# A change to a kernel

A Trainium2 kernel in Tile. Each change is traced through the code before it is run; then its result is given, and at the end why.

## The inputs

From the reference program:

~~~python
D_MODEL = 1024
BATCH = 1
SEQ = 1024
DEPTH = 1
N_MIXERS = 3
EPS = 1e-6
ATTN_GROUPS = ((128, 1), (512, 4), (2048, 16))
ATTN_N_GROUPS = len(ATTN_GROUPS)
ATTN_HEADS_PER_GROUP = 8
ATTN_HEAD_DIM = 64
ATTN_BLOCK = 128
ATTN_GROUP_WIDTH = ATTN_HEADS_PER_GROUP * ATTN_HEAD_DIM
ATTN_IN_WIDTH = ATTN_N_GROUPS * 3 * ATTN_GROUP_WIDTH
CONV_CHANNELS = D_MODEL
CONV_WIDTH = 31
HGRN_EXPAND = 128
HGRN_HEADS = D_MODEL // HGRN_EXPAND
HGRN_KEY_DIM = HGRN_HEADS * HGRN_EXPAND
HGRN_HEAD_V = D_MODEL // HGRN_HEADS
HGRN_VALUE_DIM = HGRN_HEADS * HGRN_HEAD_V
HGRN_CHUNK = 64
FFN_HIDDEN = 2816
FFN_CONV_WIDTH = 3
N_ATTN_LAYERS = len(range(0, DEPTH, N_MIXERS))
N_CONV_LAYERS = len(range(1, DEPTH, N_MIXERS))
N_HGRN_LAYERS = len(range(2, DEPTH, N_MIXERS))
kernel_name = "hybrid_dilated_attn_conformer_hgrn2_trunk"
_drawn_inputs = setup_inputs
def setup_inputs(seed: int = 0) -> dict:
    key = jax.random.key(seed)
    ks = iter(jax.random.split(key, 32))
    D = D_MODEL
    F2 = 2 * FFN_HIDDEN
    def nrm(shape, scale):
        return scale * jax.random.normal(next(ks), shape, jnp.float32)
    def gain(shape):
        return 1.0 + nrm(shape, 0.02)
    return {
        "x": nrm((BATCH, SEQ, D), 1.0),
        "mixer_norm": gain((DEPTH, D)),
        "ffn_norm": gain((DEPTH, D)),
        "attn_w_in": nrm((N_ATTN_LAYERS, D, ATTN_IN_WIDTH), D ** -0.5),
        "attn_q_gain": gain((N_ATTN_LAYERS, ATTN_N_GROUPS, ATTN_HEAD_DIM)),
        "attn_k_gain": gain((N_ATTN_LAYERS, ATTN_N_GROUPS, ATTN_HEAD_DIM)),
        "attn_w_out": nrm((N_ATTN_LAYERS, ATTN_GROUP_WIDTH, D), ATTN_GROUP_WIDTH ** -0.5),
        "conv_w_in": nrm((N_CONV_LAYERS, D, 2 * CONV_CHANNELS), D ** -0.5),
        "conv_b_in": nrm((N_CONV_LAYERS, 2 * CONV_CHANNELS), 0.02),
        "conv_dw_w": nrm((N_CONV_LAYERS, CONV_WIDTH, CONV_CHANNELS), CONV_WIDTH ** -0.5),
        "conv_dw_b": nrm((N_CONV_LAYERS, CONV_CHANNELS), 0.02),
        "conv_ln_g": gain((N_CONV_LAYERS, CONV_CHANNELS)),
        "conv_ln_b": nrm((N_CONV_LAYERS, CONV_CHANNELS), 0.02),
        "conv_w_out": nrm((N_CONV_LAYERS, CONV_CHANNELS, D), CONV_CHANNELS ** -0.5),
        "conv_b_out": nrm((N_CONV_LAYERS, D), 0.02),
        "hgrn_w_in": nrm((N_HGRN_LAYERS, D, 2 * HGRN_KEY_DIM + 2 * HGRN_VALUE_DIM), D ** -0.5),
        "hgrn_lb_logits": nrm((DEPTH, HGRN_KEY_DIM), 1.0),
        "hgrn_norm_g": gain((N_HGRN_LAYERS, HGRN_VALUE_DIM)),
        "hgrn_w_out": nrm((N_HGRN_LAYERS, HGRN_VALUE_DIM, D), HGRN_VALUE_DIM ** -0.5),
        "ffn_w_up": nrm((DEPTH, D, F2), D ** -0.5),
        "ffn_conv_w": nrm((DEPTH, FFN_CONV_WIDTH, F2), FFN_CONV_WIDTH ** -0.5),
        "ffn_conv_b": nrm((DEPTH, F2), 0.02),
        "ffn_w_down": nrm((DEPTH, FFN_HIDDEN, D), FFN_HIDDEN ** -0.5),
    }
def setup_inputs(seed=0):
    import zlib
    import numpy as np
    out = dict(_drawn_inputs(seed))
    spreads = {}
    factors = {'mixer_norm': 8.0,
     'ffn_norm': 3.78,
     'attn_q_gain': 8.0,
     'attn_k_gain': 8.0,
     'ffn_conv_b': 3.773}
    for name, (base, spread) in spreads.items():
        noise = np.random.default_rng([zlib.crc32(name.encode()), seed]).standard_normal(out[name].shape)
        drawn = base * np.exp(spread * noise) if base else spread * noise
        out[name] = __import__('jax').numpy.asarray(drawn.astype(out[name].dtype))
    for name, factor in factors.items():
        out[name] = (out[name] * factor).astype(out[name].dtype)
    return out
~~~

## The kernel

This version passes the check below.

~~~python
from contextlib import ExitStack
import concourse.bass as bass
import concourse.tile as tile
from concourse import mybir
from concourse.masks import make_identity
from concourse._compat import with_exitstack
F32 = mybir.dt.float32
F32R = mybir.dt.float32r
I32 = mybir.dt.int32
AF = mybir.ActivationFunctionType
ALU = mybir.AluOpType
AX = mybir.AxisListType
PSUM = bass.MemoryType.PSUM
DRAM = bass.MemoryType.DRAM
P = 128
S = 1024
D = 1024
KT = D // P
NH = 8
DH = 64
GW = NH * DH
DIL = (1, 4, 16)
F = 2816
NF = F // P
EPS = 1e-6
NEG = -1e30
WA = 12
WB = 12
LA = 2
T0 = 4
T = [-.55, 1.1, 1.2, 2.7, 3.05, 5.05, 6.5, 7.5, 7.6, 8.5, 9.5, 8.6]
@with_exitstack
def trunk(ctx: ExitStack, tc: tile.TileContext, x, mixer_norm, ffn_norm, w_in, q_gain, k_gain,
          w_out, w_up, conv_w, conv_b, w_down, out):
    nc = tc.nc
    const = ctx.enter_context(tc.tile_pool(name="const", bufs=1))
    hh = const.tile([P, KT, S], F32R, name="hh")
    hl = const.tile([P, KT, S], F32R, name="hl")
    ident = const.tile([P, P], F32, name="ident")
    make_identity(nc, ident)
    gbc = const.tile([P, D], F32, name="gbc")
    half = const.tile([P, 8], F32, name="half")
    nc.gpsimd.memset(half, -0.5)
    mask = const.tile([P, 2, P], F32, name="mask")
    nc.gpsimd.memset(mask, 0.0)
    nc.gpsimd.affine_select(out=mask[:, 0], in_=mask[:, 0], compare_op=ALU.is_ge, fill=NEG, base=0,
                            pattern=[[1, P]], channel_multiplier=-1)
    nc.gpsimd.affine_select(out=mask[:, 1], in_=mask[:, 1], compare_op=ALU.is_ge, fill=NEG, base=0,
                            pattern=[[-1, P]], channel_multiplier=1)
    mask2 = const.tile([P, P], F32, name="mask2")
    par = const.tile([P, P], I32, name="par")
    nc.gpsimd.iota(par, pattern=[[1, P]], base=0, channel_multiplier=1)
    nc.vector.tensor_scalar(par, par, 1, None, op0=ALU.bitwise_and)
    nc.vector.tensor_scalar(mask2, par, NEG, None, op0=ALU.mult)
    nc.gpsimd.affine_select(out=mask2, in_=mask2, compare_op=ALU.is_ge, fill=NEG, base=0,
                            pattern=[[-1, P]], channel_multiplier=1)
    gains = const.tile([P, 6], F32, name="gains")
    cw = const.tile([P, 4, 2 * NF], F32, name="cw")
    grow = const.tile([6, P], F32, name="grow")
    dram = ctx.enter_context(tc.tile_pool(name="dram", bufs=1, space=DRAM))
    ud = {(g, hf): dram.tile([S, 264], F32, name=f"ud{g}{hf}") for g in range(3) for hf in range(2)}
    od = dram.tile([S, GW], F32, name="od")
    small = ctx.enter_context(tc.tile_pool(name="small", bufs=4))
    def rstd(ss, n, count):
        t = small.tile([P, 8], F32, name="ms")
        r = small.tile([P, 8], F32, name="rs")
        nc.gpsimd.tensor_scalar(t[:, :n], ss, 1.0 / count, EPS, op0=ALU.mult, op1=ALU.add)
        nc.gpsimd.tensor_tensor(r[:, :n], t[:, :n], half[:, :n], op=ALU.pow)
        return r[:, :n]
    pw = tc.tile_pool(name="pw", bufs=1, side="left", reuse_waits="tile")
    AW = pw.__enter__()
    pa = tc.tile_pool(name="pa", bufs=1, side="right", reuse_waits="tile")
    A = pa.__enter__()
    ppa = tc.tile_pool(name="ppa", bufs=1, space=PSUM, reuse_waits="tile")
    PA = ppa.__enter__()
    class Normed:
        def __init__(self, i, xt):
            self.i, self.xt = i, xt
            self.n = A.tile([P, D], F32, name="xn", tag="sm", bufs=2)
            ss = small.tile([P, 1], F32, name="ss1")
            nc.scalar.activation(self.n, xt, AF.Square, accum_out=ss)
            self.r = rstd(ss, 1, D)
        def scale(self):
            nc.vector.scalar_tensor_tensor(self.n, self.xt, self.r, gbc, op0=ALU.mult, op1=ALU.mult)
        def turn(self, q):
            pt = PA.tile([P, 4, P], F32, name="xT", tag="s", bufs=2)
            for j in range(4):
                kt = 4 * q + j
                nc.tensor.transpose(pt[:, j], self.n[:, kt * P:(kt + 1) * P], ident)
            dst = (slice(None), slice(4 * q, 4 * q + 4), slice(self.i * P, (self.i + 1) * P))
            nc.scalar.copy(hh[dst], pt)
            nc.vector.tensor_sub(hl[dst], pt, hh[dst].bitcast(F32))
    def toks(g, t, c):
        if g == 0:
            return t[..., c * P:(c + 1) * P]
        if g == 1:
            r, b = divmod(c, 2)
            return t[..., b * 512 + r:(b + 1) * 512:4]
        return t[..., c::8]
    def rows(g, t, c):
        if g == 0:
            return t[c * P:(c + 1) * P, :]
        if g == 1:
            r, b = divmod(c, 2)
            return t[b * 512:(b + 1) * 512, :].rearrange("(n r) c -> r n c", r=4)[r]
        return t.rearrange("(n r) c -> r n c", r=8)[c]
    units = [(0, 0), (1, 0), (2, 0), (1, 1), (2, 1), (0, 1)]
    last = {2: 0, 5: 1}
    Ws = {}
    def load_x(i):
        xt = A.tile([P, D], F32, name="xt", tag="wraw", bufs=2)
        nc.sync.dma_start(xt, x[i * P:(i + 1) * P, :])
        return xt
    def load_w(u, kt):
        g, hf = units[u]
        raw = AW.tile([P, 3, 256], F32, name="raw", bufs=3)
        src = w_in[kt * P:(kt + 1) * P, g * 3 * GW:(g + 1) * 3 * GW]
        nc.sync.dma_start(raw, src.rearrange("p (t c) -> p t c", t=3)[:, :, hf * 256:(hf + 1) * 256])
        w = AW.tile([P, 2, 768], F32R, name="w", bufs=WA)
        rv = raw.rearrange("p t c -> p (t c)")
        nc.scalar.copy(w[:, 0], rv)
        (nc.vector if kt % 2 else nc.gpsimd).tensor_sub(w[:, 1], rv, w[:, 0].bitcast(F32))
        Ws[u, kt] = w
    class Block:
        def __init__(self, u, n):
            self.u = u
            self.g, self.hf = units[u]
            self.c = n
            self.has_prev = n > 0 if self.g == 0 else self.g == 1 and n % 2 == 1
            self.prev = None
            self.pT = {}
        def project(self, k):
            if k == 0:
                self.qk = PA.tile([P, 512], F32, name="qk", bufs=2)
            if k == 2:
                self.vp = PA.tile([P, 256], F32, name="vp", bufs=1)
            if k < KT:
                a, b = toks(self.g, hh[:, k], self.c), toks(self.g, hl[:, k], self.c)
                w = Ws[self.u, k]
                nc.tensor.matmul(self.qk, a, w[:, 0, :512], start=k == 0, stop=False)
                nc.tensor.matmul(self.qk, a, w[:, 1, :512], start=False, stop=False)
                nc.tensor.matmul(self.qk, b, w[:, 0, :512], start=False, stop=k == KT - 1)
            k -= 2
            if k >= 0:
                a, b = toks(self.g, hh[:, k], self.c), toks(self.g, hl[:, k], self.c)
                w = Ws[self.u, k]
                nc.tensor.matmul(self.vp, a, w[:, 0, 512:], start=k == 0, stop=False)
                nc.tensor.matmul(self.vp, a, w[:, 1, 512:], start=False, stop=False)
                nc.tensor.matmul(self.vp, b, w[:, 0, 512:], start=False, stop=k == KT - 1)
        def norm(self):
            sq = A.tile([P, 512], F32, name="sq", bufs=1)
            nc.scalar.activation(sq, self.qk, AF.Square)
            ss = small.tile([P, 8], F32, name="ss8")
            nc.vector.tensor_reduce(ss, sq.rearrange("p (h d) -> p h d", d=DH), axis=AX.X, op=ALU.add)
            self.r = rstd(ss, 8, DH)
        def scale(self):
            self.qn = A.tile([P, 8, DH], F32, name="qn", bufs=2)
            nc.vector.tensor_tensor(self.qn, self.qk.rearrange("p (h d) -> p h d", d=DH),
                                    self.r[:, :, None].to_broadcast([P, 8, DH]), op=ALU.mult)
        def values(self):
            self.v = v = A.tile([P, 4, 2, DH], F32R, name="v", bufs=4)
            vv = self.vp.rearrange("p (h d) -> p h d", h=4)
            nc.scalar.copy(v[:, :, 0], vv)
            nc.vector.tensor_sub(v[:, :, 1], vv, v[:, :, 0].bitcast(F32))
        def kept(self):
            self.kT = kT = A.tile([P, 2, 2, 2 * P], F32R, name="kT", bufs=3)
            if self.has_prev:
                for z in range(2):
                    nc.gpsimd.tensor_copy(kT[:, z, :, :P], self.prev.kT[:, z, :, P:])
        def heads_T(self):
            g = self.g
            tr = PA.tile([P, 4, P], F32, name="tr", tag="tr", bufs=2)
            for j in range(4):
                nc.tensor.transpose(tr[:, j], self.qn[:, 2 * j:2 * j + 2], ident)
            self.qT = qT = A.tile([P, 2, 2, P], F32R, name="qT", bufs=2)
            kT = self.kT
            gq, gk = gains[:, g:g + 1], gains[:, 3 + g:4 + g]
            nc.scalar.activation(qT[:, 0], tr[:, 0:2], AF.Copy, scale=gq)
            nc.vector.scalar_tensor_tensor(qT[:, 1], tr[:, 0:2], gq, qT[:, 0].bitcast(F32),
                                           op0=ALU.mult, op1=ALU.subtract)
            kc = kT[:, :, :, P:]
            nc.scalar.activation(kc[:, 0], tr[:, 2:4], AF.Copy, scale=gk)
            nc.vector.scalar_tensor_tensor(kc[:, 1], tr[:, 2:4], gk, kc[:, 0].bitcast(F32),
                                           op0=ALU.mult, op1=ALU.subtract)
        def scores(self):
            g, hf, c = self.g, self.hf, self.c
            self.lo = lo = 0 if self.has_prev else P
            self.nk = 2 if self.has_prev else 1
            sc = [PA.tile([P, 2, 2 * P], F32, name=f"s{e}", tag="s", bufs=2) for e in range(2)]
            for p in range(2):
                for n, (zq, zk) in enumerate(((0, 0), (0, 1), (1, 0))):
                    for e in range(2):
                        hd = slice(e * DH, (e + 1) * DH)
                        nc.tensor.matmul(sc[e][:, p, lo:], self.qT[hd, zq, p], self.kT[hd, zk, p, lo:],
                                         start=n == 0, stop=n == 2)
            if self.u not in last:
                st = A.tile([P, 264], F32, name="ust", bufs=3)
            else:
                self.mt = A.tile([P, 3, 264], F32, name="mt", bufs=2)
                for z, gg in enumerate([gg for gg in range(3) if gg != g]):
                    nc.sync.dma_start(self.mt[:, z], rows(g, ud[gg, hf], c))
                st = self.mt[:, 2]
            self.st = st
            self.sm = sm = A.tile([P, 4, 2 * P], F32, name="sm", tag="sm", bufs=2)
            m = mask.rearrange("p a b -> p (a b)")[:, lo:] if g < 2 else mask2
            for h in range(4):
                p, e = divmod(h, 2)
                nc.vector.tensor_tensor_reduce(
                    out=sm[:, h, lo:], in0=sc[e][:, p, lo:], in1=m, op0=ALU.add, op1=ALU.min,
                    scale=-1.0, scalar=3e38, accum_out=st[:, 256 + h:257 + h])
                nc.scalar.activation(sm[:, h, lo:], sm[:, h, lo:], AF.Exp, scale=-1.0,
                                     bias=st[:, 256 + h:257 + h], accum_out=st[:, 260 + h:261 + h])
        def weights_T(self, p):
            lo, nk = self.lo, self.nk
            pt = PA.tile([P, 2, nk, P], F32, name="pt", tag="tr", bufs=2)
            for e in range(2):
                for j in range(nk):
                    nc.tensor.transpose(pt[:, e, j], self.sm[:, 2 * p + e, lo + j * P:lo + (j + 1) * P],
                                        ident)
            self.pT[p] = pT = A.tile([P, 2, 2, nk, P], F32R, name="pT", tag="pt", bufs=2)
            nc.scalar.copy(pT[:, 0], pt)
            nc.vector.tensor_sub(pT[:, 1], pt, pT[:, 0].bitcast(F32))
        def attend(self, p):
            g, hf, c = self.g, self.hf, self.c
            nk, pT, st = self.nk, self.pT[p], self.st
            vs = (self.prev.v, self.v) if self.has_prev else (self.v,)
            if p == 0:
                self.uo = PA.tile([P, 4, 2, DH], F32, name="u", bufs=1)
            uo = self.uo
            for e in range(2):
                h = 2 * p + e
                for j in range(nk):
                    nc.tensor.matmul(uo[:, h], pT[:, 0, e, j], vs[j][:, h],
                                     start=j == 0, stop=False)
                    nc.tensor.matmul(uo[:, h, 0], pT[:, 1, e, j], vs[j][:, h, 0],
                                     start=False, stop=j == nk - 1)
            if p == 0:
                return
            nc.vector.tensor_reduce(st[:, 0:256].rearrange("p (h d) -> p h d", h=4),
                                    uo.rearrange("p h z d -> p h d z"), axis=AX.X, op=ALU.add)
            if self.u in last:
                self.merge()
            else:
                nc.sync.dma_start(rows(g, ud[g, hf], c), st)
        def merge_weights(self):
            if self.u not in last:
                return
            mt = self.mt
            nm = small.tile([P, 4], F32, name="nm")
            neg, sums = mt[:, :, 256:260], mt[:, :, 260:264]
            nc.vector.tensor_reduce(nm, neg.rearrange("p g h -> p h g"), axis=AX.X, op=ALU.min)
            e = small.tile([P, 3, 4], F32, name="e")
            nc.vector.tensor_tensor(e, nm[:, None, :].to_broadcast([P, 3, 4]), neg, op=ALU.subtract)
            nc.scalar.activation(e, e, AF.Exp)
            z3 = small.tile([P, 3, 4], F32, name="z3")
            nc.gpsimd.tensor_tensor(z3, e, sums, op=ALU.mult)
            z = small.tile([P, 4], F32, name="z")
            nc.gpsimd.tensor_add(z, z3[:, 0], z3[:, 1])
            nc.gpsimd.tensor_add(z, z, z3[:, 2])
            self.e, self.z = e, z
        def merge_others(self):
            if self.u not in last:
                return
            mt = self.mt
            rz = small.tile([P, 4], F32, name="rz")
            nc.vector.reciprocal(rz, self.z)
            self.f = f = small.tile([P, 3, 4], F32, name="f")
            nc.gpsimd.tensor_tensor(f, self.e, rz[:, None, :].to_broadcast([P, 3, 4]), op=ALU.mult)
            self.o3 = o3 = A.tile([P, 2, 4, DH], F32, name="o3", bufs=1)
            for gg in range(2):
                nc.gpsimd.tensor_tensor(o3[:, gg], mt[:, gg, 0:256].rearrange("p (h d) -> p h d", h=4),
                                        f[:, gg, :, None].to_broadcast([P, 4, DH]), op=ALU.mult)
            nc.gpsimd.tensor_add(o3[:, 0], o3[:, 0], o3[:, 1])
        def merge(self):
            hf = self.hf
            o = A.tile([P, 4, DH], F32, name="o", bufs=2)
            nc.vector.tensor_tensor(o, self.st[:, 0:256].rearrange("p (h d) -> p h d", h=4),
                                    self.f[:, 2, :, None].to_broadcast([P, 4, DH]), op=ALU.mult)
            nc.gpsimd.tensor_add(o, o, self.o3[:, 0])
            self.o = o.rearrange("p h d -> p (h d)")
            if self is not blocks[-1]:
                nc.sync.dma_start(rows(self.g, od, self.c)[:, hf * 256:(hf + 1) * 256], self.o)
    plan = []
    def at(t, f, *args):
        plan.append((t, len(plan), f, args))
    xs = {}
    def get_x(i):
        xs[i] = load_x(i)
        if i == 0:
            nc.sync.dma_start(gbc, mixer_norm.to_broadcast([P, D]))
    def first(i):
        xs[i] = Normed(i, xs[i])
    def tp_gains():
        for t in range(2):
            nc.sync.dma_start(grow[0:3, t * DH:(t + 1) * DH], q_gain)
            nc.sync.dma_start(grow[3:6, t * DH:(t + 1) * DH], k_gain)
        tp = PA.tile([P, 512], F32, name="tp", tag="tr", bufs=2)
        nc.tensor.transpose(tp[:, :6], grow, ident[:6, :6])
        nc.vector.tensor_scalar(gains[:, 0:3], tp[:, 0:3], DH ** -0.5, None, op0=ALU.mult)
        nc.vector.tensor_copy(gains[:, 3:6], tp[:, 3:6])
    blocks = [Block(u, n) for u in range(6) for n in range(8)]
    for i in range(8):
        at(8 * i - 12 if i else -20, get_x, i)
        at(8 * i - 8.5 if i > 1 else -19 + 15.45 * i, first, i)
        at(8 * i - 5.5 if i else -18, lambda i: xs[i].scale(), i)
        at(8 * i - 3.5 if i else -17, lambda i: xs[i].turn(0), i)
        at(8 * i - 3.4 if i else -16.9, lambda i: xs[i].turn(1), i)
    at(2.5, tp_gains)
    SP = WA - KT
    for u in range(6):
        for kt in range(KT):
            if u == 0:
                at(-4 + kt * 0.1, load_w, u, kt)
            elif kt < SP:
                at(64 * u - 32 + 4 * kt, load_w, u, kt)
            else:
                at(64 * u - KT + (kt - SP) + 2 + .9, load_w, u, kt)
    for i, b in enumerate(blocks):
        b.prev = blocks[i - 1] if b.has_prev else None
        for k in range(KT + 2):
            at(8 * i + k, b.project, k)
        e = 8 * i + 8
        at(e + T[0], b.norm)
        at(e + T[1], b.values)
        at(e + T[2], b.kept)
        at(e + T[3], b.scale)
        at(e + T[4], b.heads_T)
        at(e + T[5], b.scores)
        at(e + T[6], b.weights_T, 0)
        at(e + T[7], b.weights_T, 1)
        at(e + T[8], b.merge_weights)
        at(e + T[9], b.attend, 0)
        at(e + T[10], b.attend, 1)
        at(e + T[11], b.merge_others)
    Bs = {}
    wo = {}
    N = 8 * len(blocks)
    def load_wo(kt):
        wo[kt] = A.tile([P, D], F32, name="wraw", tag="wraw", bufs=2)
        nc.sync.dma_start(wo[kt], w_out[kt * P:(kt + 1) * P, :])
    def second_phase():
        nonlocal pw
        pw.__exit__(None, None, None)
        pw = tc.tile_pool(name="pb", bufs=1, side="left", reuse_waits="tile")
        Bs["B"] = B = pw.__enter__()
        Bs["x1"] = [None] * 8
        nc.sync.dma_start(gbc, ffn_norm.to_broadcast([P, D]))
    def split_wo(kt):
        wo[kt] = split(wo[kt], nc.vector if kt % 2 else nc.gpsimd)
        if kt < 2:
            load_wo(kt + 2)
    def split(raw, eng):
        B = Bs["B"]
        h = B.tile(list(raw.shape), F32R, name="wh", tag="w", bufs=WB)
        l = B.tile(list(raw.shape), F32R, name="wl", tag="w", bufs=WB)
        nc.scalar.copy(h, raw)
        eng.tensor_sub(l, raw, h.bitcast(F32))
        return h, l
    def load_x1(i):
        Bs["x1"][i] = Bs["B"].tile([P, D], F32, name=f"x1_{i}", tag="x1", bufs=8)
        tc.keep_in_program_order(nc.sync.dma_start(Bs["x1"][i], x[i * P:(i + 1) * P, :]))
    ols, oTs, ys, n2 = {}, {}, {}, {}
    def load_o(i):
        ol = A.tile([P, GW], F32, name="ol", tag="qn", bufs=2)
        w = GW if i < 7 else 256
        nc.sync.dma_start(ol[:, :w], od[i * P:(i + 1) * P, :w])
        ols[i] = ol
    def turn_o(i):
        tr = PA.tile([P, 4, P], F32, name="otr", tag="tr", bufs=2)
        for j in range(4):
            src = blocks[-1].o[:, (j - 2) * P:(j - 1) * P] if i == 7 and j > 1 else ols[i][:, j * P:(j + 1) * P]
            nc.tensor.transpose(tr[:, j], src, ident)
        oTs[i] = oT = A.tile([P, 2, 4, P], F32R, name="oT", tag="pt", bufs=2)
        nc.scalar.copy(oT[:, 0], tr)
        nc.vector.tensor_sub(oT[:, 1], tr, oT[:, 0].bitcast(F32))
    def out_project(i, hf):
        y = PA.tile([P, 512], F32, name="y", tag="qk", bufs=2)
        oT = oTs[i]
        cs = slice(hf * 512, (hf + 1) * 512)
        for kt in range(4):
            wh, wl = wo[kt]
            nc.tensor.matmul(y, oT[:, 0, kt], wh[:, cs], start=kt == 0, stop=False)
            nc.tensor.matmul(y, oT[:, 0, kt], wl[:, cs], start=False, stop=False)
            nc.tensor.matmul(y, oT[:, 1, kt], wh[:, cs], start=False, stop=kt == 3)
        x1 = Bs["x1"][i]
        nc.vector.tensor_add(x1[:, cs], x1[:, cs], y)
    at(N - 12, load_wo, 0)
    at(N - 11.9, load_wo, 1)
    at(N + 1.05, second_phase)
    for kt in range(4):
        at(N + 1.2 + 0.7 * kt, split_wo, kt)
    for i in range(8):
        t = N + T0 + 6 * i
        at(t - 6.5, load_o, i)
        at(t - 0.3, load_x1, i)
        at(t - 1.2, turn_o, i)
        at(t, out_project, i, 0)
        at(t + 3, out_project, i, 1)
        at(t + 3.1, lambda i: n2.update({i: Normed(i, Bs["x1"][i])}), i)
        at(t + 6.4, lambda i: n2[i].scale(), i)
        at(t + 9.2, lambda i: n2[i].turn(0), i)
        at(t + 9.3, lambda i: n2[i].turn(1), i)
    ET = mybir.EngineType
    ctx.enter_context(tc.manual_schedule(engines={ET.PE, ET.Activation, ET.DVE, ET.Pool}))
    for _, _, f, args in sorted(plan, key=lambda x: x[:2]):
        f(*args)
    ppa.__exit__(None, None, None)
    pa.__exit__(None, None, None)
    B, x1 = Bs["B"], Bs["x1"]
    pc = tc.tile_pool(name="pc", bufs=1, side="right", reuse_waits="tile")
    E = pc.__enter__()
    ppb = tc.tile_pool(name="ppb", bufs=1, space=PSUM, reuse_waits="tile")
    PB = ppb.__enter__()
    crow = E.tile([2 * NF, 4, P], F32, name="crow")
    nc.sync.dma_start(crow[:, 0:3], conv_w.rearrange("k (j p) -> j k p", p=P))
    nc.sync.dma_start(crow[:, 3], conv_b.rearrange("o (j p) -> (o j) p", p=P))
    C = 2
    NC = NF // C
    tasks = []
    for c in range(NC):
        a, b = c * C, c * C + 1
        if c < NC - 1:
            tasks += [("up", a)] + [("down", c - 1, i) for i in range(8) if c] + \
                [("up", NF + a), ("up", b), ("up", NF + b)]
        else:
            tasks += [("up", a), ("up", NF + a)] + [("down", c - 1, i) for i in range(4)] + \
                [("up", b), ("up", NF + b)] + [("down", c - 1, i) for i in range(4, 8)] + \
                [("down", c, i) for i in range(8)]
    need = []
    for t in tasks:
        if t[0] == "up":
            need.append(t)
        elif t[2] == 0:
            need += [("wd", t[1] * C), ("wd", t[1] * C + 1)]
    have = {}
    nxt = [0]
    def fetch(upto):
        while nxt[0] <= min(upto, len(need) - 1):
            k, j = need[nxt[0]]
            nxt[0] += 1
            if k == "up":
                src = w_up[:, j * P:(j + 1) * P].rearrange("(k p) f -> p k f", p=P)
                raw = E.tile([P, KT, P], F32, name="uraw", tag="raw", bufs=3)
            else:
                src = w_down[j * P:(j + 1) * P, :]
                raw = E.tile([P, D], F32, name="draw", tag="raw", bufs=3)
            nc.sync.dma_start(raw, src)
            have[k, j] = split(raw, nc.gpsimd)
    gates, G = {}, {}
    def up(ft):
        fetch(need.index(("up", ft)) + LA)
        wh, wl = have["up", ft]
        u = PB.tile([P, 2, 512], F32, name="u", tag="up", bufs=2)
        for t in range(2):
            for kt in range(KT):
                for n, (w, a) in enumerate(((wh, hh), (wh, hl), (wl, hh))):
                    nc.tensor.matmul(u[:, t], w[:, kt], a[:, kt, t * 512:(t + 1) * 512],
                                     start=kt == 0 and n == 0, stop=kt == KT - 1 and n == 2)
        u = u.rearrange("p a b -> p (a b)")
        c = E.tile([P, S], F32, name="c", tag="t", bufs=4)
        nc.scalar.activation(c, u, AF.Identity, scale=cw[:, 2, ft:ft + 1], bias=cw[:, 3, ft:ft + 1])
        for k in (1, 2):
            nc.vector.scalar_tensor_tensor(c[:, k:], u[:, :S - k], cw[:, 2 - k, ft:ft + 1], c[:, k:],
                                           op0=ALU.mult, op1=ALU.add)
        if ft < NF:
            nc.scalar.activation(c, c, AF.Silu)
            gates[ft] = c
            return
        j = ft - NF
        nc.vector.tensor_mul(c, gates[j], c)
        gh = E.tile([P, S], F32R, name="gh", tag="g", bufs=8)
        gl = E.tile([P, S], F32R, name="gl", tag="g", bufs=8)
        nc.scalar.copy(gh, c)
        nc.vector.tensor_sub(gl, c, gh.bitcast(F32))
        G[j] = gh, gl
    def down(c, i):
        if i == 0:
            fetch(need.index(("wd", c * C + 1)) + LA)
        ts = slice(i * P, (i + 1) * P)
        y = PB.tile([P, 2, 512], F32, name="y", tag="dn", bufs=2)
        for n in range(C):
            j = c * C + n
            (gh, gl), (wh, wl) = G[j], have["wd", j]
            for hf in range(2):
                cs = slice(hf * 512, (hf + 1) * 512)
                nc.tensor.matmul(y[:, hf], gh[:, ts], wh[:, cs], start=n == 0, stop=False)
                nc.tensor.matmul(y[:, hf], gh[:, ts], wl[:, cs], start=False, stop=False)
                nc.tensor.matmul(y[:, hf], gl[:, ts], wh[:, cs], start=False, stop=n == C - 1)
        nc.vector.tensor_add(x1[i], x1[i], y.rearrange("p a b -> p (a b)"))
        if c == NC - 1:
            nc.sync.dma_start(out[ts, :], x1[i])
    fetch(1)
    for k in range(4):
        cp = PB.tile([P, 512], F32, name="cp", tag="up", bufs=2)
        nc.tensor.transpose(cp[:, :2 * NF], crow[:, k], ident[:2 * NF, :2 * NF])
        nc.vector.tensor_copy(cw[:, k], cp[:, :2 * NF])
    for t in tasks:
        (up if t[0] == "up" else down)(*t[1:])
    ppb.__exit__(None, None, None)
    pc.__exit__(None, None, None)
    pw.__exit__(None, None, None)
_INS = ["x", "mixer_norm", "ffn_norm", "attn_w_in", "attn_q_gain", "attn_k_gain", "attn_w_out",
        "ffn_w_up", "ffn_conv_w", "ffn_conv_b", "ffn_w_down"]
_SQUEEZE = {"x", "attn_w_in", "attn_q_gain", "attn_k_gain", "attn_w_out", "ffn_w_up", "ffn_conv_w",
            "ffn_w_down"}
def kernel(**inputs):
    import numpy as np
    import concourse.bacc as bacc
    from concourse.bass_utils import run_bass_kernel_spmd
    nc = bacc.Bacc("TRN2", target_bir_lowering=False, num_devices=1, dynamic_dma_scratch_size=1024)
    arrays, args = {}, []
    for name in _INS:
        a = np.asarray(inputs[name])
        if name in _SQUEEZE:
            a = a.reshape(a.shape[1:])
        a = np.ascontiguousarray(a)
        arrays[f"in_{name}"] = a
        args.append(nc.dram_tensor(f"in_{name}", a.shape, mybir.dt.from_np(a.dtype),
                                   kind="ExternalInput").ap())
    o = nc.dram_tensor("out", (S, D), F32, kind="ExternalOutput").ap()
    with tile.TileContext(nc) as tc:
        trunk(tc, *args, o)
    r = run_bass_kernel_spmd(nc, [arrays], core_ids=[0])
    return r.results[0]["out"].reshape(1, S, D)
~~~

## The check

Each version is built for the chip and then run in the instruction-level simulator with its race detector on. The run must end, and the outputs must be finite and agree with the reference within bounds. A version can fail by a data race, a semaphore race, a deadlock, NaN or inf, wrong values, a read of memory that it has not written, or a refusal by the build. The simulator fills memory that was never written with NaN and refuses most reads of bytes that still belong to an earlier tile. Tile gives a tile its slot at its first write; tiles of one tag take their slots in the order in which the code first writes them, while other ready work may be reordered; a deadlock over slots is found when the kernel is built.

## Change 1, to the kernel above

~~~diff
--- before.py
+++ after.py
@@ -24,8 +24,8 @@
 NF = F // P
 EPS = 1e-6
 NEG = -1e30
-WA = 12
-WB = 12
+WA = 11
+WB = 10
 LA = 2
 T0 = 4
 T = [-.55, 1.1, 1.2, 2.7, 3.05, 5.05, 6.5, 7.5, 7.6, 8.5, 9.5, 8.6]
@@ -108,7 +108,7 @@
     last = {2: 0, 5: 1}
     Ws = {}
     def load_x(i):
-        xt = A.tile([P, D], F32, name="xt", tag="wraw", bufs=2)
+        xt = A.tile([P, D], F32, name="xt", tag="wraw", bufs=4)
         nc.sync.dma_start(xt, x[i * P:(i + 1) * P, :])
         return xt
     def load_w(u, kt):
@@ -194,7 +194,7 @@
                         nc.tensor.matmul(sc[e][:, p, lo:], self.qT[hd, zq, p], self.kT[hd, zk, p, lo:],
                                          start=n == 0, stop=n == 2)
             if self.u not in last:
-                st = A.tile([P, 264], F32, name="ust", bufs=3)
+                st = A.tile([P, 264], F32, name="ust", bufs=2)
             else:
                 self.mt = A.tile([P, 3, 264], F32, name="mt", bufs=2)
                 for z, gg in enumerate([gg for gg in range(3) if gg != g]):
@@ -336,7 +336,7 @@
     wo = {}
     N = 8 * len(blocks)
     def load_wo(kt):
-        wo[kt] = A.tile([P, D], F32, name="wraw", tag="wraw", bufs=2)
+        wo[kt] = A.tile([P, D], F32, name="wraw", tag="wraw", bufs=4)
         nc.sync.dma_start(wo[kt], w_out[kt * P:(kt + 1) * P, :])
     def second_phase():
         nonlocal pw
@@ -346,9 +346,7 @@
         Bs["x1"] = [None] * 8
         nc.sync.dma_start(gbc, ffn_norm.to_broadcast([P, D]))
     def split_wo(kt):
-        wo[kt] = split(wo[kt], nc.vector if kt % 2 else nc.gpsimd)
-        if kt < 2:
-            load_wo(kt + 2)
+        wo[kt] = split(wo[kt], nc.gpsimd if kt == 1 else nc.vector)
     def split(raw, eng):
         B = Bs["B"]
         h = B.tile(list(raw.shape), F32R, name="wh", tag="w", bufs=WB)
@@ -370,7 +368,7 @@
         for j in range(4):
             src = blocks[-1].o[:, (j - 2) * P:(j - 1) * P] if i == 7 and j > 1 else ols[i][:, j * P:(j + 1) * P]
             nc.tensor.transpose(tr[:, j], src, ident)
-        oTs[i] = oT = A.tile([P, 2, 4, P], F32R, name="oT", tag="pt", bufs=2)
+        oTs[i] = oT = A.tile([P, 2, 4, P], F32R, name="oT", tag="wraw", bufs=4)
         nc.scalar.copy(oT[:, 0], tr)
         nc.vector.tensor_sub(oT[:, 1], tr, oT[:, 0].bitcast(F32))
     def out_project(i, hf):
@@ -384,20 +382,19 @@
             nc.tensor.matmul(y, oT[:, 1, kt], wh[:, cs], start=False, stop=kt == 3)
         x1 = Bs["x1"][i]
         nc.vector.tensor_add(x1[:, cs], x1[:, cs], y)
-    at(N - 12, load_wo, 0)
-    at(N - 11.9, load_wo, 1)
     at(N + 1.05, second_phase)
     for kt in range(4):
-        at(N + 1.2 + 0.7 * kt, split_wo, kt)
+        at(N - 12, load_wo, kt)
+        at(N + (1.2, 1.3, 3.2, 3.3)[kt], split_wo, kt)
     for i in range(8):
         t = N + T0 + 6 * i
-        at(t - 6.5, load_o, i)
+        at(t - 8, load_o, i)
         at(t - 0.3, load_x1, i)
-        at(t - 1.2, turn_o, i)
+        at(t - 3.1 if i else t - 2.2, turn_o, i)
         at(t, out_project, i, 0)
         at(t + 3, out_project, i, 1)
         at(t + 3.1, lambda i: n2.update({i: Normed(i, Bs["x1"][i])}), i)
-        at(t + 6.4, lambda i: n2[i].scale(), i)
+        at(t + 5.9, lambda i: n2[i].scale(), i)
         at(t + 9.2, lambda i: n2[i].turn(0), i)
         at(t + 9.3, lambda i: n2[i].turn(1), i)
     ET = mybir.EngineType
~~~

### Trace

1. The diff in order.
 - `WA` 12→11: tag `w` in `AW`, and `SP = WA - KT` goes from 4 to 3. `WB` 12→10: tag `w` in pool `pb`.
 - `load_x` and `load_wo`: tag `wraw`, bufs 2→4.
 - `ust`: bufs 3→2.
 - `split_wo`: no chained load; the subtract is on Pool for kt 1 and on DVE otherwise.
 - `oT`: tag `pt`→`wraw`, bufs 4.
 - Schedule: all four `load_wo` at N-12; splits at N+1.2, 1.3, 3.2, 3.3; `load_o` at t-8; `turn_o` at t-3.1 (t-2.2 for i=0); second `scale` at t+5.9.

2. Space, in bytes per partition.
 - `const`: 32768·2 + 512 + 4096 + 32 + 1024 + 512 + 512 + 32 + 704 + 512 = 73472. `small`: 416·4 = 1664.
 - `AW`: raw 3·3072 = 9216 plus w 11·6144 = 67584, giving 76800.
 - `A`: sm 8192, wraw 16384, sq 2048, qn 4096, v 8192, kT 12288, qT 4096, ust 2112, mt 6336, pt 8192, o3 2048, o 2048, giving 76032.
 - Sum: 73472 + 1664 + 76800 + 76032 = 227968.
 - The Trainium skill gives 224 KiB = 229376 active. Less the 1024 set by `dynamic_dma_scratch_size=1024`, that is 228352, so 384 remain. The old total was 226976. It fits, unless the builder reserves more than 384 bytes unseen.
 - `pb`: 10·4096 + 8·4096 = 73728, below the 76800 that it replaces while `A` is still open. The last phase has `E` at 63488 and is far below.

3. Does `WA = 11` starve or overtake a projection?
 - For kt ≥ 3 the load is at 64u - 8 + (kt-3) + 2.9 = 64u - 5.1 + (kt-3). It takes the slot of (u-1, kt-3).
 - That weight's last use is `project(k)` of block 8u-1 with k = kt-3+2, at 64u - 8 + kt - 1 = 64u - 6 + (kt-3), which is 0.9 earlier.
 - u=1, kt=3: load 58.9, last use 58. u=5, kt=7: load 318.9, last use 318. First use of (5,7) is at 327.
 - For kt < 3 the load is at 64u - 32 + 4kt, into one of the three slots beyond the eight of unit u-1; u=1 takes never-used slots. This closes.

4. Is `ust` with two slots enough? `st` is first written in `scores` at e+5.05 and last read by the DMA traced at e+9.5. The next but one block writes at e+21.05. Every accessor is traced before that write, so the wait is on earlier work.

5. Tag `wraw`: xt, then wo raw, then oT, in four slots.
 - xt 7 is loaded at 44 and last read by `scale` at 50.5, long before N-12 = 372. The four `load_wo` tiles therefore find all slots free.
 - `oT` 0 is first written at N+1.8. By then `split_wo(0)` at N+1.2 and `split_wo(1)` at N+1.3 have been traced, and each ends the reads of its raw tile, so slots come back from earlier instructions. `oT` 1 is written at N+6.9, after the splits at N+3.2 and N+3.3.
 - Each `oT` is released by `out_project(i,1)` at t+3. `oT` 4 at N+24.9 wants a slot whose user ended by N+7. All closed.
 - Size: oT is 2·4·128·4 = 4096, the same as [P, D] fp32.

6. The splits and `out_project`. `out_project(0,0)` at N+4 unpacks `wo[kt]` as a pair, and all four splits are traced by N+3.3. `second_phase` at N+1.05 precedes the first split and follows the last `project` at 8·47+9 = N+1. `tensor_sub` of two SBUF operands starting at partition 0 is legal on DVE and Pool alike.

7. Tag `qn`, two slots, with `load_o` moved earlier. Order of first writes, with N = 384:
 - b46 qn 378.7; ol0 380; ol1 386; b47 qn 386.7; ol2 392.
 - ol0 takes b45's slot (`heads_T` at 371.05). ol1 takes b46's (379.05). b47's qn needs ol0 gone: `turn_o(0)` is at 385.8, earlier than 386.7. ol2 takes b47's (387.05). ol3 at 398 takes ol1's (`turn_o(1)` at 390.9).
 - The margin at b47 is 0.9, and without the -2.2 it would not depend on earlier work only. It closes.

8. Is `od` written before the earlier `load_o`? Block 40+i merges at 337.5 + 8i; `load_o(i)` is at 380 + 6i. i=0: 337.5 before 380; i=6: 385.5 before 416. i=7 loads only columns below 256, written by unit 2; its other half comes from `blocks[-1].o`, merged at 393.5, before `turn_o(7)` at 426.9. Tile orders accesses from trace order.

9. `scale` at t+5.9 follows the `Normed` at t+3.1 that makes `r`, and precedes the `turn` at t+9.2. gbc is reloaded at N+1.05, after the last first-phase `scale` at 50.5. For tag `sm`: n2[0] at 391.1 takes b46's slot (freed 383.5), and n2[1] at 397.1 takes b47's (391.5).

10. `WB = 10`: five weight pairs in the FFN. Is there always a free pair?
 - Opening: `wo` holds 8 slots, all ended by `out_project(7,1)`. `fetch(1)` follows.
 - Middle: need runs u2, wd0, wd1, uN2, u3, uN3, u4. At `down(0,0)`, `fetch` reaches u3; u1 and uN1 are done, leaving wd0, wd1, uN2, u3. At `up(3)`, u4 takes the pair of wd0, whose eight downs are done.
 - Last: need is u20, uN20, wd18, wd19, u21, uN21, wd20, wd21. At `down(9,0)`, `fetch` brings u21 and uN21. At `up(21)`, wd20 enters: wd18, wd19, u21, uN21, wd20 fill exactly five, and uN20's pair is free.
 - At `up(NF + 21)`, wd21 enters while wd18 and wd19 are still needed by `down(9,4..7)`, which is traced later.

11. Does wd21 deadlock? Under strict rotation it would want wd18's pair. Act would block at `nc.scalar.copy(h, raw)`, its own `Identity` for that `up` would sit behind it, DVE would stall, and `down(9,6)` would lack a `dn` slot: a cycle. But Tile allocates from a pool of free slots, not by rotation. u21's pair is ended by the matmuls of `up(21)`, all traced before. The live set is then wd18, wd19, uN21, wd20, wd21: five pairs, exactly 10 slots. The wait is on earlier PE work that needs nothing from the blocked copy, so it clears.

12. Forecast. Nothing alters the arithmetic apart from the engine of some subtracts. The two tight points are 384 bytes of SBUF and the fifth weight pair at `up(NF + 21)`. The riskiest new access is the first write of wd21's split, closed by the end of u21's reads in `up(21)`. The version is expected to pass; the leading alternative is a slot deadlock there.

Verdict before the run: it passes the check (chance of passing: 75 in 100).

### Result

The version passed the check.

## Why change 1 passed

A near version deadlocked:

~~~text
DeadlockException: Deadlock detected!
Tile oT_6934 (needed by I-6935, InstTensorCopy from kernel.py::372) is waiting for a slot of tag 'wraw' of pool 'pa' (bufs=4); all of that tag's slots are held by wraw_6663, wraw_6665, wraw_6667, wraw_6669.
If the tiles on a line above must be live at the same time, raise bufs= for their tag or give some of them another tag.
  line 518, in kernel: with tile.TileContext(nc) as tc:
~~~

From that version to this one:

~~~diff
--- before.py
+++ after.py
@@ -391,5 +391,5 @@
         at(t - 8, load_o, i)
         at(t - 0.3, load_x1, i)
-        at(t - 3.1, turn_o, i)
+        at(t - 3.1 if i else t - 2.2, turn_o, i)
         at(t, out_project, i, 0)
         at(t + 3, out_project, i, 1)
~~~

The riskiest place is the first write of `oT` for i=0, now in tag `wraw`. All four slots are filled by `load_wo` at N-12, and each frees only when `split_wo` has read its raw tile: `nc.scalar.copy(h, raw)`, then `eng.tensor_sub(l, raw, ...)`.

With `t - 3.1` and t = N+4, `turn_o(0)` stands at N+0.9, ahead of `second_phase` (N+1.05) and the first splits (N+1.2, N+1.3). The message shows the result: `oT_6934` waits for a `wraw` slot while all four are held by the `wraw_...` tiles. It does not print the rest of the cycle. Likely it is the Activation order: `manual_schedule` includes `ET.Activation`, so the `oT` copy precedes the split copies that would free its slot. A build deadlock gives no program.

`at(t - 3.1 if i else t - 2.2, turn_o, i)` moves the write to N+1.8, behind the splits of kt 0 and 1, so it waits only on earlier work. Later tiles keep -3.1: `oT` 1 comes at N+6.9, after the splits at N+3.2 and N+3.3. The deciding rule, from the code and the message, is that under `manual_schedule` a write on a listed engine must not want a slot that cannot come free without work placed later on its own engine.

On a chip. No chip run of this version is shown, and a pass in the simulator leaves that open.

The trace in hindsight. Step 5 decided it: it sets `oT` 0 at N+1.8 against the splits at N+1.2 and N+1.3. Step 7 is false in "without the -2.2 it would not depend on earlier work only": with -3.1 `turn_o(0)` is at 384.9, still before b47's qn at 386.7, a margin of 1.8 rather than 0.9; the -2.2 protects `wraw`, not `qn`. Step 12 names the fifth weight pair as riskiest and passes over the `wraw` write. Steps 2 and 11 rested on the builder's reserve and its free-slot choice; the pass settles that the space fits and that wd21 does not deadlock.

To carry over. When a tile moves into a tag whose slots are all held by staging tiles, compare its first write's place in the manual schedule with the instructions that end those tiles' reads, especially for the first trip.
